# A change to a kernel

A Trainium2 kernel in Tile for eight cores. Each change is traced through the code before it is run; then its result is given, and at the end why.

## The inputs

From the reference program:

~~~python
D_MODEL = 1024
BATCH = 1
SEQ = 2048
DEPTH = 1
N_Q_HEADS = 16
N_KV_HEADS = 2
HEAD_DIM = 64
Q_GROUP = N_Q_HEADS // N_KV_HEADS
ATTN_WIDTH = N_Q_HEADS * HEAD_DIM
KV_WIDTH = N_KV_HEADS * HEAD_DIM
WINDOW = 128
BLOCK = 128
NEG_INF = -1e30
NUM_BUCKETS = 32
MAX_DISTANCE = 128
POOL_WINDOWS = (2, 4, 8, 16)
N_POOL_GROUPS = 4
POOL_WIDTH = D_MODEL
POOL_GROUP_WIDTH = POOL_WIDTH // N_POOL_GROUPS
DEEPNORM_ALPHA = (2 * DEPTH) ** 0.25
DEEPNORM_BETA = (8 * DEPTH) ** -0.25
LN_EPS = 1e-5
SPLITS = (ATTN_WIDTH, KV_WIDTH, KV_WIDTH, ATTN_WIDTH, POOL_WIDTH, POOL_WIDTH, D_MODEL, D_MODEL)
IN_WIDTH = sum(SPLITS)
kernel_name = "hybrid_swa_sink_pool_deepnorm_adaln"
_drawn_inputs = setup_float32
def setup_float32(seed: int = 0) -> dict:
    key = jax.random.key(0)
    ks = jax.random.split(key, 16)
    f32 = jnp.float32
    n = lambda k, shape: jax.random.normal(k, shape, f32)
    return {
        "x": n(ks[0], (BATCH, SEQ, D_MODEL)),
        "c": n(ks[1], (BATCH, D_MODEL)),
        "rel_bias": 0.5 * n(ks[2], (NUM_BUCKETS, N_Q_HEADS)),
        "w_ada": 0.1 * D_MODEL ** -0.5 * n(ks[3], (DEPTH, D_MODEL, 3 * D_MODEL)),
        "b_ada": 0.01 * n(ks[4], (DEPTH, 3 * D_MODEL)),
        "w_in": D_MODEL ** -0.5 * n(ks[5], (DEPTH, D_MODEL, IN_WIDTH)),
        "sinks": n(ks[6], (DEPTH, N_Q_HEADS)),
        "w_pool_mix": POOL_GROUP_WIDTH ** -0.5 * n(ks[7], (DEPTH, N_POOL_GROUPS, POOL_GROUP_WIDTH, POOL_GROUP_WIDTH)),
        "pool_scale": 1.0 + 0.1 * n(ks[8], (DEPTH, POOL_WIDTH)),
        "w_attn_proj": DEEPNORM_BETA * ATTN_WIDTH ** -0.5 * n(ks[9], (DEPTH, ATTN_WIDTH, D_MODEL)),
        "w_pool_proj": DEEPNORM_BETA * POOL_WIDTH ** -0.5 * n(ks[10], (DEPTH, POOL_WIDTH, D_MODEL)),
        "w_out": DEEPNORM_BETA * D_MODEL ** -0.5 * n(ks[11], (DEPTH, D_MODEL, D_MODEL)),
        "ln_gain": 1.0 + 0.02 * n(ks[12], (DEPTH, D_MODEL)),
        "ln_bias": 0.02 * n(ks[13], (DEPTH, D_MODEL)),
    }
def setup_float32(seed=0):
    import zlib
    import numpy as np
    out = dict(_drawn_inputs(seed))
    spreads = {}
    factors = {'c': 4.439,
     'rel_bias': 8.0,
     'w_ada': 4.447,
     'b_ada': 8.0,
     'sinks': 8.0,
     'pool_scale': 7.063,
     'w_attn_proj': 3.191,
     'ln_gain': 2.89,
     'ln_bias': 2.747}
    for name, (base, spread) in spreads.items():
        noise = np.random.default_rng([zlib.crc32(name.encode()), seed]).standard_normal(out[name].shape)
        drawn = base * np.exp(spread * noise) if base else spread * noise
        out[name] = __import__('jax').numpy.asarray(drawn.astype(out[name].dtype))
    for name, factor in factors.items():
        out[name] = (out[name] * factor).astype(out[name].dtype)
    return out
def setup_inputs():
    return {k: jnp.asarray(v).astype(jnp.bfloat16) for k, v in setup_float32(0).items()}
~~~

## The kernel

This version passes the check below.

~~~python
import math
import ml_dtypes
import numpy as np
from concourse import bass, mybir
from concourse.libnrt import (
    PhysicalAddress,
    get_dma_mask_from_physical,
    logical_to_physical_core_id,
)
F32 = mybir.dt.float32
BF16 = mybir.dt.bfloat16
U16 = mybir.dt.uint16
ACT = mybir.ActivationFunctionType
ALU = mybir.AluOpType
D = 1024
KC = 8
H = 16
ALPHA = 2.0 ** 0.25
EPS = 1e-5
BIG = 1e30
NWIN = 11
PIECES = ((0, 64), (64, 64), (128, 64), (192, 32), (224, 32))
NP = len(PIECES)
class InOrder:
    def __init__(self, tc, engine):
        self._tc = tc
        self._engine = engine
    def __getattr__(self, name):
        call = getattr(self._engine, name)
        def issue(*args, **kwargs):
            return self._tc.keep_in_program_order(call(*args, **kwargs))
        return issue
WINDOWS = (2, 4, 8, 16)
AXES = ("core_a", "core_b", "hbm")
def input_shard_spec():
    return {
        "w_ada": (None, None, AXES),
        "b_ada": (None, AXES),
    }
def _bucket(dist):
    d = np.maximum(dist, 1).astype(np.float32)
    large = 16 + (np.log(d / np.float32(16)) / np.float32(math.log(128 / 16)) * np.float32(16)).astype(np.int32)
    large = np.minimum(large, 31)
    return np.where(dist < 16, dist, large)
def _constants():
    m = np.arange(256)
    onehot = -(np.arange(32)[:, None] == _bucket(m % 128)[None, :]).astype(np.float32)
    i = np.arange(128)
    upper = (i[None, :] > i[:, None]).astype(np.float32)
    consts = np.zeros((128, 128 * 4), np.float32)
    half = 0.5 * (i[:, None] % 64 == i[None, :] % 64)
    quart = 0.25 * (i[:, None] % 32 == i[None, :] % 32)
    pairs = np.concatenate([half, half * np.where(i[:, None] < 64, 1.0, -1.0), quart], axis=1).astype(np.float32)
    consts[:, 0:128] = np.eye(128)
    consts[:, 128:256] = upper
    consts[:, 256:384] = upper.T
    consts[:, 384:512] = 1.0 - upper.T
    perpid = np.zeros((8, 66), np.float32)
    for p in range(8):
        for g, w in enumerate(WINDOWS):
            t = np.arange(16)
            perpid[p, g * 16:(g + 1) * 16] = w / np.minimum(t + 1, w) if p == 0 else 1.0
        perpid[p, 64] = 0.0 if p == 0 else 1.0
        perpid[p, 65] = BIG if p == 0 else 0.0
    return (
        onehot.astype(ml_dtypes.bfloat16),
        consts.astype(ml_dtypes.bfloat16),
        upper.astype(np.uint16),
        perpid,
        pairs,
    )
def kernel(tc, ins, outs):
    nc = tc.nc
    pe, act, dve, pool, sp = (InOrder(tc, e) for e in (nc.tensor, nc.scalar, nc.vector, nc.gpsimd, nc.sync))
    out = outs[0]
    x, c, rel_bias = ins["x"], ins["c"], ins["rel_bias"]
    w_in = ins["w_in"][0]
    onehot_np, consts_np, upper_np, perpid_np, pairs_np = _constants()
    onehot_d = nc.inline_tensor(onehot_np, name="k_onehot")
    consts_d = nc.inline_tensor(consts_np, name="k_consts")
    upper_d = nc.inline_tensor(upper_np, name="k_upper")
    perpid_d = nc.inline_tensor(perpid_np, name="k_perpid")
    pairs_d = nc.inline_tensor(pairs_np, name="k_pairs")
    import contextlib
    es = contextlib.ExitStack()
    with es:
        sb = es.enter_context(tc.sbuf_pool(name="sb", bufs=1))
        ps = es.enter_context(tc.psum_pool(name="ps", bufs=1))
        def T(shape, dt, name, **kw):
            return sb.tile(shape, dt, name=name, **kw)
        PO = tc.keep_in_program_order
        warm = T([1, 1], F32, "warm")
        nc.vector.memset(warm[:], 0.0)
        nc.scalar.activation(warm[:], warm[:], ACT.Tanh)
        c_sb = T([128, 8], BF16, "c_sb")
        nc.sync.dma_start(c_sb[:], c[0, :].rearrange("(p j) -> p j", j=8))
        wada = T([128, 8, 384], BF16, "wada", tag="tm")
        wada_v = ins["w_ada"][0].rearrange("(p j) n -> p j n", j=8)
        for i in range(2):
            nc.sync.dma_start(wada[:, 4 * i:4 * i + 4, :], wada_v[:, 4 * i:4 * i + 4, :])
        onehot = T([32, 256], BF16, "onehot")
        nc.scalar.dma_start(onehot[:], onehot_d[:, :])
        rb = T([32, H], BF16, "rb")
        nc.scalar.dma_start(rb[:], rel_bias[:, :])
        bada = T([128, 3], BF16, "bada")
        with nc.allow_non_contiguous_dma(reason="small vector"):
            nc.scalar.dma_start(bada[:], ins["b_ada"][0, :].rearrange("(f p) -> p f", p=128))
        consts = T([128, 4, 128], BF16, "consts")
        nc.scalar.dma_start(consts[:], consts_d[:, :].rearrange("p (a b) -> p a b", a=4))
        ident = consts[:, 0, :]
        mgt = consts[:, 1, :]
        mTp = consts[:, 2, :]
        mTc = consts[:, 3, :]
        pid = nc.sync.partition_id()
        xt = T([128, 3, D], BF16, "xt")
        x0 = x[0]
        nc.sync.dma_start(xt[:, 1:3, :], x0[bass.ds(pid * 256, 256), :].rearrange("(t p) d -> p t d", p=128))
        nc.sync.dma_start(xt[:, 0, :], x0[bass.ds(((pid * 2 + 15) % 16) * 128, 128), :])
        w_kv = T([128, 8, 256], BF16, "w_kv")
        perpid = T([128, 66], F32, "perpid")
        upper = T([128, 128], U16, "upper")
        sinks = T([128, H], BF16, "sinks")
        nc.scalar.dma_start(sinks[:], ins["sinks"][0:1, :].to_broadcast([128, H]))
        flag = perpid[:, 64:65]
        negflag = perpid[:, 65:66]
        def wtile(name):
            return sb.tile([128, 8, 512], BF16, name=name, tag="win", bufs=NWIN)
        class W:
            def __init__(self, name, src):
                v = src.rearrange("(k p) n -> p k n", p=128)
                self.v = v
                self.name = name
                self.h = []
            def load(self, i, pieces=1):
                t = wtile(self.name)
                self.h.append(t)
                n = 512 // pieces
                for q in range(pieces):
                    PO(nc.sync.dma_start(t[:, :, q * n:(q + 1) * n], self.v[:, :, i * 512 + q * n:i * 512 + (q + 1) * n]))
            def col(self, k, c0, n=128):
                return self.h[c0 // 512][:, k, c0 % 512:c0 % 512 + n]
        th_c = T([128, 8], F32, "th_c")
        silc = T([128, 8], F32, "silc")
        silb = T([128, 8], BF16, "silb")
        act.activation(th_c[:], c_sb[:], ACT.Tanh, scale=0.5)
        dve.scalar_tensor_tensor(silc[:], th_c[:], 1.0, c_sb[:], ALU.add, ALU.mult)
        dve.tensor_scalar(silb[:], silc[:], 0.5, None, ALU.mult)
        negb1 = T([128, H, 128], BF16, "negb1")
        def bias_block(jb):
            bp = ps.tile([128, 32, H], F32, name="bias_ps", tag="s", bufs=2)
            for jj in range(32):
                j = jb * 32 + jj
                pe.matmul(bp[:, jj, :], onehot[:, 128 - j:256 - j], rb[:], start=True, stop=True)
            return bp
        def bias_evac(jb, bp):
            src = bp[:].rearrange("p j h -> p h j")
            dst = negb1[:, :, jb * 32:(jb + 1) * 32]
            if jb:
                act.copy(dst, src)
            else:
                dve.tensor_copy(dst, src)
        bias_evac(0, bias_block(0))
        mod_ps = ps.tile([128, 3], F32, name="mod_ps", tag="g", bufs=3)
        for f in range(3):
            for j in range(8):
                pe.matmul(mod_ps[:, f:f + 1], wada[:, j, f * 128:(f + 1) * 128], silb[:, j:j + 1], start=(j == 0), stop=(j == 7))
        mine = T([128, 3], F32, "mine")
        dve.tensor_tensor(mine[:], mod_ps[:], bada[:], ALU.add)
        every = T([128, 8, 3], F32, "every")
        w_q = W("w_q", w_in[:, 0:1024])
        w_ag = W("w_ag", w_in[:, 1280:2304])
        w_pin = W("w_pin", w_in[:, 2304:3328])
        w_pg = W("w_pg", w_in[:, 3328:4352])
        w_ma = W("w_ma", w_in[:, 4352:5376])
        w_mp = W("w_mp", w_in[:, 5376:6400])
        w_ap = W("w_ap", ins["w_attn_proj"][0])
        w_pp = W("w_pp", ins["w_pool_proj"][0])
        w_out = W("w_out", ins["w_out"][0])
        with tc.collective(replica_groups=[list(range(8))], shared_outs=[every[:]], sems=1) as cc:
            (recv,) = cc.sems
            cc.remote_dma_broadcast_einops(every[:], mine[:], remote_sem=recv, repeat="R p f -> S p R f")
            PO(nc.gpsimd.tensor_copy(w_kv[:, 0, 0:1], mine[:, 0:1]))
            cc.wait_inc(recv, 16, acquire=[every[:]])
        nc.sync.dma_start(w_kv[:], w_in[:, 1024:1280].rearrange("(k p) n -> p k n", p=128))
        w_q.load(0, 2)
        PO(nc.sync.dma_start(perpid[:], perpid_d[bass.ds(pid, 1), :].to_broadcast([128, 66])))
        PO(nc.sync.dma_start(upper[:], upper_d[:, :]))
        w_q.load(1, 2)
        for wt in (w_ag, w_pin):
            wt.load(0)
            wt.load(1)
        wmix = T([128, 4, 2, 256], BF16, "wmix")
        sp.dma_start(wmix[:], ins["w_pool_mix"][0].rearrange("g (a p) n -> p g a n", p=128))
        pscale_b = T([128, 8], BF16, "pscale_b")
        with nc.allow_non_contiguous_dma(reason="small vector"):
            sp.dma_start(pscale_b[:], ins["pool_scale"][0, :].rearrange("(k p) -> p k", p=128))
        for wt in (w_pg, w_ma, w_mp):
            wt.load(0)
            wt.load(1)
        for i in range(2):
            w_ap.load(i)
            w_pp.load(i)
        gain = T([128, 512], BF16, "gain")
        lnb = T([128, 512], BF16, "lnb")
        for hf in range(2):
            hs = slice(hf * 512, (hf + 1) * 512)
            sp.dma_start(gain[hf * 64:(hf + 1) * 64, :], ins["ln_gain"][0:1, hs].to_broadcast([64, 512]))
            sp.dma_start(lnb[hf * 64:(hf + 1) * 64, :], ins["ln_bias"][0:1, hs].to_broadcast([64, 512]))
        gain4 = T([128, 256], BF16, "gain4")
        lnb4 = T([128, 256], BF16, "lnb4")
        for hf in range(4):
            hs = slice(hf * 256, (hf + 1) * 256)
            sp.dma_start(gain4[hf * 32:(hf + 1) * 32, :], ins["ln_gain"][0:1, hs].to_broadcast([32, 256]))
            sp.dma_start(lnb4[hf * 32:(hf + 1) * 32, :], ins["ln_bias"][0:1, hs].to_broadcast([32, 256]))
        pairs = T([128, 3, 128], F32, "pairs")
        sp.dma_start(pairs[:], pairs_d[:, :].rearrange("p (a b) -> p a b", a=3))
        w_out.load(0)
        w_out.load(1)
        ev = every[:].rearrange("p r f -> p (r f)")
        negsink = T([128, H], F32, "negsink")
        dve.tensor_scalar(negsink[:], sinks[:], -1.0, None, ALU.mult)
        bias_evac(1, bias_block(1))
        xT = T([128, KC, 384], BF16, "xT", tag="xp")
        for kp in range(4):
            pt = ps.tile([128, 2, 384], BF16, name="xT_ps", tag="s", bufs=2)
            for a in range(2):
                for t in (1, 2, 0):
                    pe.transpose(pt[:, a, t * 128:(t + 1) * 128], xt[:, t, (2 * kp + a) * 128:(2 * kp + a + 1) * 128], ident)
            if kp % 2:
                act.copy(xT[:, 2 * kp:2 * kp + 2, :], pt[:])
            else:
                dve.tensor_copy(xT[:, 2 * kp:2 * kp + 2, :], pt[:])
        b2 = bias_block(2)
        b3 = bias_block(3)
        kk = T([128, 2, 384], BF16, "kk")
        vv = T([128, 3, 128], BF16, "vv")
        ones = T([128, 128], BF16, "ones")
        pool.memset(ones[:], 1.0)
        scol = T([128, 8], F32, "scol")
        dve.tensor_scalar(scol[:], ev[:, 8:16], 1.0, None, ALU.add)
        uT = T([128, KC, 384], BF16, "uT")
        for k in range(KC):
            if k % 3 == 2:
                act.activation(uT[:, k, :], xT[:, k, :], ACT.Identity, bias=ev[:, k:k + 1], scale=scol[:, k:k + 1])
            else:
                dve.tensor_scalar(uT[:, k, :], xT[:, k, :], scol[:, k:k + 1], ev[:, k:k + 1], ALU.mult, ALU.add)
        k_ps = ps.tile([128, 384], F32, name="k_ps", tag="g", bufs=3)
        for k in range(KC):
            pe.matmul(k_ps[:], w_kv[:, k, 0:128], uT[:, k, :], start=(k == 0), stop=(k == 7))
        for g in range(2):
            act.copy(kk[0:64, g, :], k_ps[g * 64:(g + 1) * 64, :])
            dve.tensor_copy(kk[64:128, g, :], k_ps[g * 64:(g + 1) * 64, :])
        v_ps = ps.tile([128, 3, 128], F32, name="v_ps", tag="g", bufs=3)
        for t in range(3):
            for k in range(KC):
                pe.matmul(v_ps[:, t, :], uT[:, k, t * 128:(t + 1) * 128], w_kv[:, k, 128:256], start=(k == 0), stop=(k == 7))
        dve.tensor_scalar(vv[:], v_ps[:], 0.5, None, ALU.mult)
        bias_evac(2, b2)
        bias_evac(3, b3)
        negb0 = T([128, H, 128], BF16, "negb0")
        mfl = T([128, 128], BF16, "mfl")
        pool.tensor_scalar(mfl[:], mgt, negflag, None, ALU.mult)
        for hh in range(2):
            hs = slice(hh * 8, hh * 8 + 8)
            pool.tensor_tensor(negb0[:, hs, :], negb1[:, hs, :], mfl[:].unsqueeze(1).to_broadcast([128, 8, 128]), ALU.add)
        qT = T([128, 8, 256], BF16, "qT", tag="qy")
        sga = T([128, 8, 256], BF16, "sga")
        sgp = T([128, 8, 256], BF16, "sgp")
        tm = T([128, 8, 2, 256], F32, "tm")
        pin = T([128, 8, 272], BF16, "pin", tag="xp")
        pooled = T([128, 8, 256], BF16, "pooled")
        gaT = T([128, 8, 256], BF16, "gaT")
        gpT = T([128, 8, 256], BF16, "gpT")
        pscale = T([128, 8], F32, "pscale")
        def dense_mm(wt, cp):
            pt = ps.tile([128, 2, 256], F32, name="dense_ps", tag="g", bufs=3)
            for a in range(2):
                for k in range(KC):
                    pe.matmul(pt[:, a, :], wt.col(k, cp * 256 + a * 128), uT[:, k, 128:384], start=(k == 0), stop=(k == 7))
            return pt
        def u_q(cp):
            pt = dense_mm(w_q, cp)
            return lambda: act.mul(qT[:, 2 * cp:2 * cp + 2, :], pt[:], -0.125)
        def u_gate(wl, dst, cp):
            pt = dense_mm(wl, cp)
            def evac():
                tg = sb.tile([128, 2, 256], F32, name="tg", tag="tg", bufs=2)
                act.activation(tg[:], pt[:], ACT.Tanh, scale=0.5)
                dve.scalar_tensor_tensor(dst[:, 2 * cp:2 * cp + 2, :], tg[:], 1.0, pt[:], ALU.add, ALU.mult)
            return evac
        def u_m(wl, which, cp):
            pt = dense_mm(wl, cp)
            return lambda: act.activation(tm[:, 2 * cp:2 * cp + 2, which, :], pt[:], ACT.Tanh, scale=0.5)
        def u_pin(gi):
            pts = []
            for ch in (2 * gi, 2 * gi + 1):
                pt = ps.tile([128, 272], F32, name="pin_ps", tag="g", bufs=3)
                for k in range(KC):
                    pe.matmul(pt[:], w_pin.col(k, ch * 128), uT[:, k, 112:384], start=(k == 0), stop=(k == 7))
                pts.append(pt)
                act.copy(pin[:, ch, :], pt[:])
            def evac():
                two = pin[:, 2 * gi:2 * gi + 2, :]
                pool.tensor_scalar(two[:, :, 0:16], two[:, :, 0:16], flag, None, ALU.mult)
                w = 1
                lo = 0
                src = two
                while w < WINDOWS[gi]:
                    nxt = sb.tile([128, 2, 272], F32, name="ptree", tag="ptree", bufs=2)
                    pool.tensor_tensor(nxt[:, :, lo + w:272], src[:, :, lo + w:272], src[:, :, lo:272 - w], ALU.add)
                    lo += w
                    w *= 2
                    src = nxt
                corr = perpid[:, gi * 16:(gi + 1) * 16].unsqueeze(1).to_broadcast([128, 2, 16])
                pool.tensor_tensor(src[:, :, 16:32], src[:, :, 16:32], corr, ALU.mult)
                pool.tensor_scalar(src[:, :, 16:272], src[:, :, 16:272], 1.0 / w, None, ALU.mult)
                pool.tensor_tensor(pooled[:, 2 * gi:2 * gi + 2, :], src[:, :, 16:272], two[:, :, 16:272], ALU.subtract)
            return evac
        def mix(gi):
            pt = ps.tile([128, 2, 256], F32, name="mix_ps", tag="g", bufs=3)
            for a in range(2):
                for b in range(2):
                    pe.matmul(pt[:, a, :], wmix[:, gi, b, a * 128:(a + 1) * 128], pooled[:, 2 * gi + b, :], start=(b == 0), stop=(b == 1))
            for a in range(2):
                oc = 2 * gi + a
                dve.scalar_tensor_tensor(gpT[:, oc, :], pt[:, a, :], pscale[:, oc:oc + 1], sgp[:, oc, :], ALU.mult, ALU.mult)
        st_ = {}
        def A(b, g, half):
            if half == 0:
                st_[(b, g)] = (
                    sb.tile([128, 8], F32, name="negm", tag="negm", bufs=3),
                    sb.tile([128, 8], F32, name="rsum", tag="rsum", bufs=3),
                    sb.tile([128, 8], F32, name="ske", tag="ske", bufs=3),
                    sb.tile([128, 8, 128], BF16, name="P", tag="P", bufs=3),
                )
            negm, rsum, ske, P = st_[(b, g)]
            negb = negb0 if b == 0 else negb1
            sp_ = ps.tile([128, 2, 2, 256], F32, name="s_ps", tag="s", bufs=2)
            for pr in range(2):
                for e in range(2):
                    hp = slice(e * 64, (e + 1) * 64)
                    pe.matmul(sp_[:, e, pr, :], qT[hp, g * 4 + half * 2 + pr, b * 128:(b + 1) * 128], kk[hp, g, b * 128:b * 128 + 256], start=True, stop=True)
            def post():
                dve.copy_predicated(sp_[:, :, :, 128:256], upper[:].unsqueeze(1).unsqueeze(1).to_broadcast([128, 2, 2, 128]), sp_[:, :, :, 0:128])
                nS = sb.tile([128, 4, 128], F32, name="nS", tag="nS", bufs=2)
                for a in range(4):
                    hl = half * 4 + a
                    h = g * 8 + hl
                    dve.tensor_tensor_reduce(out=nS[:, a, :], in0=sp_[:, a % 2, a // 2, 128:256], in1=negb[:, h, :], scale=1.0, scalar=negsink[:, h:h + 1], op0=ALU.add, op1=ALU.min, accum_out=negm[:, hl:hl + 1])
                    act.activation(P[:, hl, :], nS[:, a, :], ACT.Exp, bias=negm[:, hl:hl + 1], scale=-1.0, accum_out=rsum[:, hl:hl + 1])
                if half:
                    sk = sb.tile([128, 8], F32, name="sk", tag="sk", bufs=2)
                    dve.tensor_tensor(sk[:], negm[:], negsink[:, g * 8:(g + 1) * 8], ALU.subtract)
                    act.activation(ske[:], sk[:], ACT.Exp)
            return post
        def N(b, g):
            negm, rsum, ske, P = st_[(b, g)]
            def post():
                den = sb.tile([128, 8], F32, name="den", tag="den", bufs=2)
                dve.tensor_tensor(den[:], rsum[:], ske[:], ALU.add)
                rden = sb.tile([128, 8], F32, name="rden", tag="rden", bufs=2)
                dve.reciprocal(rden[:], den[:])
                for hl in range(8):
                    dve.tensor_scalar(P[:, hl, :], P[:, hl, :], rden[:, hl:hl + 1], None, ALU.mult)
            return post
        PT_t = {}
        def TR(b, g):
            P = st_[(b, g)][3]
            pt = ps.tile([128, 8, 128], BF16, name="pt_ps", tag="pt", bufs=1)
            for hl in range(8):
                pe.transpose(pt[:, hl, :], P[:, hl, :], ident)
            def post():
                PTp = sb.tile([128, 8, 128], BF16, name="PTp", tag="PTp", bufs=2)
                PTc = sb.tile([128, 8, 128], BF16, name="PTc", tag="PTc", bufs=2)
                dve.tensor_tensor(PTp[:], pt[:], mTp.unsqueeze(1).to_broadcast([128, 8, 128]), ALU.mult)
                dve.tensor_tensor(PTc[:], pt[:], mTc.unsqueeze(1).to_broadcast([128, 8, 128]), ALU.mult)
                PT_t[(b, g)] = (PTp, PTc)
            return post
        def V(b, g):
            PTp, PTc = PT_t[(b, g)]
            av = ps.tile([128, 4, 128], F32, name="av_ps", tag="g", bufs=3)
            for n, (tt, PT) in enumerate(((b, PTp), (b + 1, PTc))):
                for e in range(2):
                    pe.matmul(av[e * 64:(e + 1) * 64, :, :], vv[:, tt, g * 64:(g + 1) * 64], PT[:, e::2, :], start=(n == 0), stop=(n == 1))
            return lambda: dve.tensor_tensor(gaT[:, g * 4:(g + 1) * 4, b * 128:(b + 1) * 128], av[:], sga[:, g * 4:(g + 1) * 4, b * 128:(b + 1) * 128], ALU.mult)
        gcol = T([128, 8], F32, "gcol")
        gdiag = sb.tile([128, 8, 128], BF16, name="gdiag", tag="PTp", bufs=2)
        gbc = T([128, D], BF16, "gbc")
        def gate_diag():
            pool.tensor_scalar(gcol[:], ev[:, 16:24], 1.0, 0.5 / ALPHA, ALU.add, ALU.mult)
            pool.tensor_tensor(gdiag[:], ident.unsqueeze(1).to_broadcast([128, 8, 128]), gcol[:].unsqueeze(2).to_broadcast([128, 8, 128]), ALU.mult)
            pool.tensor_scalar(pscale[:], pscale_b[:], 0.5, None, ALU.mult)
        def gate_mm(i):
            gp = ps.tile([128, 4, 128], F32, name="gate_ps", tag="g", bufs=3)
            pe.matmul(gp[:], ones[:], gdiag[:, 4 * i:4 * i + 4, :], start=True, stop=True)
            return lambda: act.copy(gbc[:, i * 512:(i + 1) * 512], gp[:].rearrange("p a b -> p (a b)"))
        ag = lambda i: u_gate(w_ag, sga, i)
        pg = lambda i: u_gate(w_pg, sgp, i)
        ma = lambda i: u_m(w_ma, 0, i)
        mp = lambda i: u_m(w_mp, 1, i)
        plan = [
            (lambda: u_q(0), []),
            (lambda: u_q(1), []),
            (lambda: u_q(2), [lambda: A(0, 0, 0)]),
            (lambda: u_q(3), [lambda: A(0, 0, 1)]),
            (lambda: ag(0), [lambda: A(1, 0, 0)]),
            (lambda: ag(1), [lambda: N(0, 0), lambda: gate_mm(0), lambda: gate_mm(1)]),
            (lambda: ag(2), [lambda: A(1, 0, 1)]),
            (lambda: ag(3), [lambda: A(0, 1, 0)]),
            (lambda: u_pin(0), [lambda: N(1, 0)]),
            (lambda: u_pin(1), [lambda: A(0, 1, 1)]),
            (lambda: u_pin(2), [lambda: TR(0, 0)]),
            (lambda: u_pin(3), [lambda: A(1, 1, 0)]),
            (lambda: pg(0), [lambda: V(0, 0), lambda: N(0, 1)]),
            (lambda: pg(1), [lambda: A(1, 1, 1)]),
            (lambda: pg(2), [lambda: TR(1, 0)]),
            (lambda: pg(3), [lambda: V(1, 0), lambda: N(1, 1)]),
            (lambda: ma(0), [lambda: TR(0, 1)]),
            (lambda: ma(1), [lambda: V(0, 1)]),
            (lambda: ma(2), [lambda: TR(1, 1)]),
            (lambda: ma(3), [lambda: V(1, 1)]),
        ]
        pending = None
        for unit, extra in plan:
            if pending is not None:
                pending()
            posts = [e() for e in extra]
            nxt = unit()
            for p in posts:
                p()
            pending = nxt
            if unit is plan[1][0]:
                gate_diag()
        for i in range(4):
            nxt = mp(i)
            pending()
            mix(i)
            pending = nxt
        pending()
        eps_t = T([128, 1], F32, "eps_t")
        dve.memset(eps_t[:], EPS / (ALPHA * ALPHA))
        one_t = T([128, 1], F32, "one_t")
        dve.memset(one_t[:], 1.0)
        warm2 = T([128, 1], F32, "warm2")
        act.activation(warm2[:], tm[:, 7, 1, 255:256], ACT.Sqrt, bias=one_t[:], scale=0.0)
        for hf in range(2):
            for k in range(KC):
                pool.tensor_tensor(w_out.h[hf][:, k, :], w_out.h[hf][:, k, :], gbc[:, hf * 512:(hf + 1) * 512], ALU.mult)
        yT = T([128, 8, 256], BF16, "yT", tag="qy")
        rcv, osb = [], []
        for q, (t0, n) in enumerate(PIECES):
            r_t = sb.tile([128, 8, 8 * n], BF16, name="rcv", tag="win", bufs=NWIN)
            pool.memset(r_t[:].rearrange("p r d -> p (r d)").bitcast(mybir.dt.uint32), 0)
            rcv.append(r_t)
            osb.append(T([128, 8 * n], BF16, f"osb{q}"))
        group = [list(range(8))]
        def proj(t0, n, dcs):
            ts = slice(t0, t0 + n)
            for dc in dcs:
                pp = ps.tile([128, 2, n], F32, name="proj_ps", tag="g", bufs=3)
                for w, (wt, src) in enumerate(((w_ap, gaT), (w_pp, gpT))):
                    for k in range(KC):
                        pe.matmul(pp[:, w, :], wt.col(k, dc * 128), src[:, k, ts], start=(k == 0), stop=(k == 7))
                y2 = sb.tile([128, 2, n], F32, name="y2", tag="y2", bufs=2)
                dve.scalar_tensor_tensor(y2[:], tm[:, dc, :, ts], 1.0, pp[:], ALU.add, ALU.mult)
                dve.tensor_tensor(yT[:, dc, ts], y2[:, 0, :], y2[:, 1, :], ALU.add)
        def z_mm(q):
            t0, n = PIECES[q]
            parts = 128 // n
            w = 8 * n
            t, r0 = t0 // 128, t0 % 128
            zp = ps.tile([128, w], F32, name="z_ps", tag="s", bufs=2)
            for k in range(-1, KC):
                for hf in range(parts):
                    if k < 0:
                        lhs, rhs = ident[:, r0:r0 + n], xt[:, 1 + t, hf * w:(hf + 1) * w]
                    else:
                        lhs, rhs = yT[:, k, t0:t0 + n], w_out.col(k, hf * w, w)
                    pe.matmul(zp[hf * n:(hf + 1) * n, :], lhs, rhs, start=(k < 0), stop=(k == 7))
            return zp
        def ln_stats(q, zp):
            n = PIECES[q][1]
            st = sb.tile([128, 6], F32, name="st", tag="st", bufs=2)
            dve.bn_stats(st[:], zp[:])
            mv = sb.tile([128, 3], F32, name="mv", tag="mv", bufs=2)
            dve.bn_aggr(mv[:, 0:2], st[:])
            tp = ps.tile([128, 3], F32, name="stat_ps", tag="pt", bufs=1)
            if n == 64:
                pe.matmul(tp[:, 0:2], pairs[:, 0, :], mv[:, 0:2], start=True, stop=True)
                pe.matmul(tp[:, 2:3], pairs[:, 1, :], mv[:, 0:1], start=True, stop=True)
            else:
                dve.tensor_tensor(mv[:, 2:3], mv[:, 0:1], mv[:, 0:1], ALU.mult)
                pe.matmul(tp[:], pairs[:, 2, :], mv[:], start=True, stop=True)
            return tp
        def ln_apply(q, zp, tp):
            n = PIECES[q][1]
            w = 8 * n
            ts_ = sb.tile([128, 3], F32, name="stat", tag="stat", bufs=2)
            dve.tensor_copy(ts_[:], tp[:])
            std = sb.tile([128, 1], F32, name="std", tag="std", bufs=2)
            var = sb.tile([128, 1], F32, name="var", tag="var", bufs=2)
            if n == 64:
                dve.scalar_tensor_tensor(var[:], ts_[:, 2:3], ts_[:, 2:3], ts_[:, 1:2], ALU.mult, ALU.add)
                act.activation(std[:], var[:], ACT.Sqrt, bias=eps_t[:], scale=1.0)
            else:
                t1 = sb.tile([128, 1], F32, name="t1", tag="t1", bufs=2)
                dve.scalar_tensor_tensor(t1[:], ts_[:, 0:1], ts_[:, 0:1], ts_[:, 2:3], ALU.mult, ALU.subtract)
                dve.scalar_tensor_tensor(var[:], t1[:], 0.0, ts_[:, 1:2], ALU.min, ALU.subtract)
                act.activation(std[:], var[:], ACT.Sqrt, bias=eps_t[:], scale=-1.0)
            o1 = sb.tile([128, w], F32, name="o1", tag="tg", bufs=2)
            dve.scalar_tensor_tensor(o1[:], zp[:], ts_[:, 0:1], (gain if n == 64 else gain4)[:], ALU.subtract, ALU.mult)
            rstd = sb.tile([128, 1], F32, name="rstd", tag="rstd", bufs=2)
            dve.reciprocal(rstd[:], std[:])
            dve.scalar_tensor_tensor(osb[q][:], o1[:], rstd[:], (lnb if n == 64 else lnb4)[:], ALU.mult, ALU.add)
            send(q)
        def send(q):
            dst = rcv[q][:]
            sem = tcc.sems[q]
            for arm in tc.SwitchCoreId([mybir.EngineType.Pool], n=128):
                rank = arm.logical % 8
                base = arm.logical - rank
                phys = [logical_to_physical_core_id(base + r, arm.node_id_4) for r in range(8)]
                if rank == 0:
                    if q == 0:
                        tcc.wait_entry_barrier(synchronizes=[r[:] for r in rcv])
                    total = sum(bin(get_dma_mask_from_physical(phys[r], phys[0])).count("1") for r in range(1, 8))
                    tcc.wait_inc(sem, total, acquire=[dst])
                else:
                    pa = PhysicalAddress.from_phys(phys[0], node_id=arm.node_id_4)
                    tcc.remote_dma(
                        dst[:, rank, :], osb[q][:], remote_sem=sem, pid=pa.pnc, routing_id=pa.rid,
                        dma_engine_mask=get_dma_mask_from_physical(phys[rank], phys[0]),
                    )
            t0, n = PIECES[q]
            parts = 128 // n
            ov = out[0].rearrange("(r t) (h d) -> h t r d", r=8, h=parts)[:, t0:t0 + n]
            for hf in range(parts):
                sp.dma_start(ov[hf, :, 0, :], osb[q][hf * n:(hf + 1) * n, :])
            for hf in range(parts):
                eng = act if q == NP - 1 and hf % 2 else sp
                eng.dma_start(ov[hf, :, 1:8, :], rcv[q][hf * n:(hf + 1) * n, 1:8, :])
        with tc.collective(replica_groups=group, shared_outs=[r[:] for r in rcv], sems=NP) as tcc:
            proj(0, 128, range(8))
            proj(128, 64, range(0, 2))
            z0 = z_mm(0)
            proj(128, 64, range(2, 3))
            s0 = ln_stats(0, z0)
            proj(128, 64, range(3, 4))
            ln_apply(0, z0, s0)
            z1 = z_mm(1)
            proj(128, 64, range(4, 5))
            s1 = ln_stats(1, z1)
            proj(128, 64, range(5, 8))
            ln_apply(1, z1, s1)
            proj(192, 64, range(0, 2))
            z2 = z_mm(2)
            proj(192, 64, range(2, 3))
            s2 = ln_stats(2, z2)
            proj(192, 64, range(3, 4))
            ln_apply(2, z2, s2)
            proj(192, 64, range(4, 8))
            z3 = z_mm(3)
            z4 = z_mm(4)
            s3 = ln_stats(3, z3)
            ln_apply(3, z3, s3)
            s4 = ln_stats(4, z4)
            ln_apply(4, z4, s4)
~~~

## The check

Each version is built for the chip and then run in the instruction-level simulator with its race detector on. The run must end, and the outputs must be finite and agree with the reference within bounds. A version can fail by a data race, a semaphore race, a deadlock, NaN or inf, wrong values, a read of memory that it has not written, or a refusal by the build. The simulator fills memory that was never written with NaN and refuses most reads of bytes that still belong to an earlier tile. Tile gives a tile its slot at its first write; tiles of one tag take their slots in the order in which the code first writes them, while other ready work may be reordered; a deadlock over slots is found when the kernel is built.

## Change 1, to the kernel above

~~~diff
--- before.py
+++ after.py
@@ -89,6 +89,12 @@
         def T(shape, dt, name, **kw):
             return sb.tile(shape, dt, name=name, **kw)
         PO = tc.keep_in_program_order
+        idle = T([128, 512], BF16, "idle")
+        nc.vector.memset(idle[:], 0.0)
+        def keep_warm(n):
+            for _ in range(n):
+                wp = ps.tile([128, 512], F32, name="warm_ps", tag="pt", bufs=1)
+                pe.matmul(wp[:], idle[:, 0:128], idle[:], start=True, stop=True)
         warm = T([1, 1], F32, "warm")
         nc.vector.memset(warm[:], 0.0)
         nc.scalar.activation(warm[:], warm[:], ACT.Tanh)
@@ -155,10 +161,11 @@
         def bias_evac(jb, bp):
             src = bp[:].rearrange("p j h -> p h j")
             dst = negb1[:, :, jb * 32:(jb + 1) * 32]
-            if jb:
+            if jb % 2:
                 act.copy(dst, src)
             else:
                 dve.tensor_copy(dst, src)
+        keep_warm(8)
         bias_evac(0, bias_block(0))
         mod_ps = ps.tile([128, 3], F32, name="mod_ps", tag="g", bufs=3)
         for f in range(3):
@@ -219,19 +226,20 @@
         ev = every[:].rearrange("p r f -> p (r f)")
         negsink = T([128, H], F32, "negsink")
         dve.tensor_scalar(negsink[:], sinks[:], -1.0, None, ALU.mult)
-        bias_evac(1, bias_block(1))
-        xT = T([128, KC, 384], BF16, "xT", tag="xp")
-        for kp in range(4):
-            pt = ps.tile([128, 2, 384], BF16, name="xT_ps", tag="s", bufs=2)
-            for a in range(2):
-                for t in (1, 2, 0):
-                    pe.transpose(pt[:, a, t * 128:(t + 1) * 128], xt[:, t, (2 * kp + a) * 128:(2 * kp + a + 1) * 128], ident)
-            if kp % 2:
-                act.copy(xT[:, 2 * kp:2 * kp + 2, :], pt[:])
-            else:
-                dve.tensor_copy(xT[:, 2 * kp:2 * kp + 2, :], pt[:])
-        b2 = bias_block(2)
-        b3 = bias_block(3)
+        for jb in range(1, 4):
+            bias_evac(jb, bias_block(jb))
+            keep_warm(1)
+        xts = []
+        for kp in range(2):
+            pt = ps.tile([128, 4, 512], BF16, name="xT_ps", tag="s", bufs=2)
+            for t0, t1 in ((1, 3), (0, 1)):
+                for a in range(4):
+                    for t in range(t0, t1):
+                        pe.transpose(pt[:, a, t * 128:(t + 1) * 128], xt[:, t, (4 * kp + a) * 128:(4 * kp + a + 1) * 128], ident)
+                if kp == 0:
+                    keep_warm(1)
+            xts.append(pt)
+        keep_warm(4)
         kk = T([128, 2, 384], BF16, "kk")
         vv = T([128, 3, 128], BF16, "vv")
         ones = T([128, 128], BF16, "ones")
@@ -240,10 +248,11 @@
         dve.tensor_scalar(scol[:], ev[:, 8:16], 1.0, None, ALU.add)
         uT = T([128, KC, 384], BF16, "uT")
         for k in range(KC):
-            if k % 3 == 2:
-                act.activation(uT[:, k, :], xT[:, k, :], ACT.Identity, bias=ev[:, k:k + 1], scale=scol[:, k:k + 1])
+            src = xts[k // 4][:, k % 4, 0:384]
+            if k % 2:
+                act.activation(uT[:, k, :], src, ACT.Identity, bias=ev[:, k:k + 1], scale=scol[:, k:k + 1])
             else:
-                dve.tensor_scalar(uT[:, k, :], xT[:, k, :], scol[:, k:k + 1], ev[:, k:k + 1], ALU.mult, ALU.add)
+                dve.tensor_scalar(uT[:, k, :], src, scol[:, k:k + 1], ev[:, k:k + 1], ALU.mult, ALU.add)
         k_ps = ps.tile([128, 384], F32, name="k_ps", tag="g", bufs=3)
         for k in range(KC):
             pe.matmul(k_ps[:], w_kv[:, k, 0:128], uT[:, k, :], start=(k == 0), stop=(k == 7))
@@ -255,8 +264,6 @@
             for k in range(KC):
                 pe.matmul(v_ps[:, t, :], uT[:, k, t * 128:(t + 1) * 128], w_kv[:, k, 128:256], start=(k == 0), stop=(k == 7))
         dve.tensor_scalar(vv[:], v_ps[:], 0.5, None, ALU.mult)
-        bias_evac(2, b2)
-        bias_evac(3, b3)
         negb0 = T([128, H, 128], BF16, "negb0")
         mfl = T([128, 128], BF16, "mfl")
         pool.tensor_scalar(mfl[:], mgt, negflag, None, ALU.mult)
@@ -267,7 +274,7 @@
         sga = T([128, 8, 256], BF16, "sga")
         sgp = T([128, 8, 256], BF16, "sgp")
         tm = T([128, 8, 2, 256], F32, "tm")
-        pin = T([128, 8, 272], BF16, "pin", tag="xp")
+        pin = T([128, 8, 272], BF16, "pin")
         pooled = T([128, 8, 256], BF16, "pooled")
         gaT = T([128, 8, 256], BF16, "gaT")
         gpT = T([128, 8, 256], BF16, "gpT")
@@ -280,25 +287,31 @@
             return pt
         def u_q(cp):
             pt = dense_mm(w_q, cp)
-            return lambda: act.mul(qT[:, 2 * cp:2 * cp + 2, :], pt[:], -0.125)
+            def evac():
+                act.mul(qT[:, 2 * cp:2 * cp + 2, :], pt[:], -0.125)
+            return evac
         def u_gate(wl, dst, cp):
             pt = dense_mm(wl, cp)
             def evac():
                 tg = sb.tile([128, 2, 256], F32, name="tg", tag="tg", bufs=2)
                 act.activation(tg[:], pt[:], ACT.Tanh, scale=0.5)
-                dve.scalar_tensor_tensor(dst[:, 2 * cp:2 * cp + 2, :], tg[:], 1.0, pt[:], ALU.add, ALU.mult)
+                return lambda: dve.scalar_tensor_tensor(dst[:, 2 * cp:2 * cp + 2, :], tg[:], 1.0, pt[:], ALU.add, ALU.mult)
             return evac
         def u_m(wl, which, cp):
             pt = dense_mm(wl, cp)
-            return lambda: act.activation(tm[:, 2 * cp:2 * cp + 2, which, :], pt[:], ACT.Tanh, scale=0.5)
+            def evac():
+                act.activation(tm[:, 2 * cp:2 * cp + 2, which, :], pt[:], ACT.Tanh, scale=0.5)
+            return evac
         def u_pin(gi):
             pts = []
+            wpin = sb.tile([128, 2, 256], BF16, name="wpin", tag="wpin", bufs=2)
             for ch in (2 * gi, 2 * gi + 1):
                 pt = ps.tile([128, 272], F32, name="pin_ps", tag="g", bufs=3)
                 for k in range(KC):
                     pe.matmul(pt[:], w_pin.col(k, ch * 128), uT[:, k, 112:384], start=(k == 0), stop=(k == 7))
                 pts.append(pt)
                 act.copy(pin[:, ch, :], pt[:])
+                act.mul(wpin[:, ch % 2, :], pt[:, 16:272], float(WINDOWS[gi]))
             def evac():
                 two = pin[:, 2 * gi:2 * gi + 2, :]
                 pool.tensor_scalar(two[:, :, 0:16], two[:, :, 0:16], flag, None, ALU.mult)
@@ -313,17 +326,18 @@
                     src = nxt
                 corr = perpid[:, gi * 16:(gi + 1) * 16].unsqueeze(1).to_broadcast([128, 2, 16])
                 pool.tensor_tensor(src[:, :, 16:32], src[:, :, 16:32], corr, ALU.mult)
-                pool.tensor_scalar(src[:, :, 16:272], src[:, :, 16:272], 1.0 / w, None, ALU.mult)
-                pool.tensor_tensor(pooled[:, 2 * gi:2 * gi + 2, :], src[:, :, 16:272], two[:, :, 16:272], ALU.subtract)
+                pool.tensor_tensor(pooled[:, 2 * gi:2 * gi + 2, :], src[:, :, 16:272], wpin[:], ALU.subtract)
             return evac
         def mix(gi):
             pt = ps.tile([128, 2, 256], F32, name="mix_ps", tag="g", bufs=3)
             for a in range(2):
                 for b in range(2):
                     pe.matmul(pt[:, a, :], wmix[:, gi, b, a * 128:(a + 1) * 128], pooled[:, 2 * gi + b, :], start=(b == 0), stop=(b == 1))
-            for a in range(2):
-                oc = 2 * gi + a
-                dve.scalar_tensor_tensor(gpT[:, oc, :], pt[:, a, :], pscale[:, oc:oc + 1], sgp[:, oc, :], ALU.mult, ALU.mult)
+            def post():
+                for a in range(2):
+                    oc = 2 * gi + a
+                    dve.scalar_tensor_tensor(gpT[:, oc, :], pt[:, a, :], pscale[:, oc:oc + 1], sgp[:, oc, :], ALU.mult, ALU.mult)
+            return post
         st_ = {}
         def A(b, g, half):
             if half == 0:
@@ -389,11 +403,15 @@
         def gate_diag():
             pool.tensor_scalar(gcol[:], ev[:, 16:24], 1.0, 0.5 / ALPHA, ALU.add, ALU.mult)
             pool.tensor_tensor(gdiag[:], ident.unsqueeze(1).to_broadcast([128, 8, 128]), gcol[:].unsqueeze(2).to_broadcast([128, 8, 128]), ALU.mult)
-            pool.tensor_scalar(pscale[:], pscale_b[:], 0.5, None, ALU.mult)
         def gate_mm(i):
             gp = ps.tile([128, 4, 128], F32, name="gate_ps", tag="g", bufs=3)
             pe.matmul(gp[:], ones[:], gdiag[:, 4 * i:4 * i + 4, :], start=True, stop=True)
             return lambda: act.copy(gbc[:, i * 512:(i + 1) * 512], gp[:].rearrange("p a b -> p (a b)"))
+        def w_out_scale(k0, k1):
+            def post():
+                for k in range(k0, k1):
+                    dve.tensor_tensor(w_out.h[1][:, k, :], w_out.h[1][:, k, :], gbc[:, 512:1024], ALU.mult)
+            return post
         ag = lambda i: u_gate(w_ag, sga, i)
         pg = lambda i: u_gate(w_pg, sgp, i)
         ma = lambda i: u_m(w_ma, 0, i)
@@ -404,7 +422,7 @@
             (lambda: u_q(2), [lambda: A(0, 0, 0)]),
             (lambda: u_q(3), [lambda: A(0, 0, 1)]),
             (lambda: ag(0), [lambda: A(1, 0, 0)]),
-            (lambda: ag(1), [lambda: N(0, 0), lambda: gate_mm(0), lambda: gate_mm(1)]),
+            (lambda: ag(1), [lambda: N(0, 0)]),
             (lambda: ag(2), [lambda: A(1, 0, 1)]),
             (lambda: ag(3), [lambda: A(0, 1, 0)]),
             (lambda: u_pin(0), [lambda: N(1, 0)]),
@@ -415,44 +433,46 @@
             (lambda: pg(1), [lambda: A(1, 1, 1)]),
             (lambda: pg(2), [lambda: TR(1, 0)]),
             (lambda: pg(3), [lambda: V(1, 0), lambda: N(1, 1)]),
-            (lambda: ma(0), [lambda: TR(0, 1)]),
-            (lambda: ma(1), [lambda: V(0, 1)]),
+            (lambda: ma(0), [lambda: TR(0, 1), lambda: gate_mm(0)]),
+            (lambda: ma(1), [lambda: V(0, 1), lambda: gate_mm(1)]),
             (lambda: ma(2), [lambda: TR(1, 1)]),
             (lambda: ma(3), [lambda: V(1, 1)]),
+            (lambda: mp(0), [lambda: w_out_scale(0, 4)]),
+            (lambda: mp(1), [lambda: mix(0), lambda: w_out_scale(4, 8)]),
+            (lambda: mp(2), [lambda: mix(1)]),
+            (lambda: mp(3), [lambda: mix(2)]),
         ]
         pending = None
         for unit, extra in plan:
-            if pending is not None:
-                pending()
+            late = pending() if pending is not None else None
             posts = [e() for e in extra]
-            nxt = unit()
+            pending = unit()
             for p in posts:
                 p()
-            pending = nxt
+            if late is not None:
+                late()
             if unit is plan[1][0]:
                 gate_diag()
-        for i in range(4):
-            nxt = mp(i)
-            pending()
-            mix(i)
-            pending = nxt
-        pending()
+        for gi in range(4):
+            pool.tensor_scalar(pscale[:, 2 * gi:2 * gi + 2], pscale_b[:, 2 * gi:2 * gi + 2], 0.5 / WINDOWS[gi], None, ALU.mult)
         eps_t = T([128, 1], F32, "eps_t")
         dve.memset(eps_t[:], EPS / (ALPHA * ALPHA))
         one_t = T([128, 1], F32, "one_t")
         dve.memset(one_t[:], 1.0)
+        for k in range(KC):
+            pool.tensor_tensor(w_out.h[0][:, k, :], w_out.h[0][:, k, :], gbc[:, 0:512], ALU.mult)
+        mix3 = mix(3)
+        pending()
+        mix3()
         warm2 = T([128, 1], F32, "warm2")
         act.activation(warm2[:], tm[:, 7, 1, 255:256], ACT.Sqrt, bias=one_t[:], scale=0.0)
-        for hf in range(2):
-            for k in range(KC):
-                pool.tensor_tensor(w_out.h[hf][:, k, :], w_out.h[hf][:, k, :], gbc[:, hf * 512:(hf + 1) * 512], ALU.mult)
         yT = T([128, 8, 256], BF16, "yT", tag="qy")
-        rcv, osb = [], []
+        rcv = []
         for q, (t0, n) in enumerate(PIECES):
             r_t = sb.tile([128, 8, 8 * n], BF16, name="rcv", tag="win", bufs=NWIN)
-            pool.memset(r_t[:].rearrange("p r d -> p (r d)").bitcast(mybir.dt.uint32), 0)
+            flat = r_t[:].rearrange("p r d -> p (r d)").bitcast(mybir.dt.uint32)
+            (dve if q == 2 else pool).memset(flat, 0)
             rcv.append(r_t)
-            osb.append(T([128, 8 * n], BF16, f"osb{q}"))
         group = [list(range(8))]
         def proj(t0, n, dcs):
             ts = slice(t0, t0 + n)
@@ -484,7 +504,7 @@
             dve.bn_stats(st[:], zp[:])
             mv = sb.tile([128, 3], F32, name="mv", tag="mv", bufs=2)
             dve.bn_aggr(mv[:, 0:2], st[:])
-            tp = ps.tile([128, 3], F32, name="stat_ps", tag="pt", bufs=1)
+            tp = ps.tile([128, 3], F32, name="stat_ps", tag="g", bufs=3)
             if n == 64:
                 pe.matmul(tp[:, 0:2], pairs[:, 0, :], mv[:, 0:2], start=True, stop=True)
                 pe.matmul(tp[:, 2:3], pairs[:, 1, :], mv[:, 0:1], start=True, stop=True)
@@ -511,7 +531,7 @@
             dve.scalar_tensor_tensor(o1[:], zp[:], ts_[:, 0:1], (gain if n == 64 else gain4)[:], ALU.subtract, ALU.mult)
             rstd = sb.tile([128, 1], F32, name="rstd", tag="rstd", bufs=2)
             dve.reciprocal(rstd[:], std[:])
-            dve.scalar_tensor_tensor(osb[q][:], o1[:], rstd[:], (lnb if n == 64 else lnb4)[:], ALU.mult, ALU.add)
+            dve.scalar_tensor_tensor(rcv[q][:, 0, :], o1[:], rstd[:], (lnb if n == 64 else lnb4)[:], ALU.mult, ALU.add)
             send(q)
         def send(q):
             dst = rcv[q][:]
@@ -528,40 +548,36 @@
                 else:
                     pa = PhysicalAddress.from_phys(phys[0], node_id=arm.node_id_4)
                     tcc.remote_dma(
-                        dst[:, rank, :], osb[q][:], remote_sem=sem, pid=pa.pnc, routing_id=pa.rid,
+                        dst[:, rank, :], dst[:, 0, :], remote_sem=sem, pid=pa.pnc, routing_id=pa.rid,
                         dma_engine_mask=get_dma_mask_from_physical(phys[rank], phys[0]),
                     )
             t0, n = PIECES[q]
             parts = 128 // n
             ov = out[0].rearrange("(r t) (h d) -> h t r d", r=8, h=parts)[:, t0:t0 + n]
             for hf in range(parts):
-                sp.dma_start(ov[hf, :, 0, :], osb[q][hf * n:(hf + 1) * n, :])
-            for hf in range(parts):
                 eng = act if q == NP - 1 and hf % 2 else sp
-                eng.dma_start(ov[hf, :, 1:8, :], rcv[q][hf * n:(hf + 1) * n, 1:8, :])
+                eng.dma_start(ov[hf], rcv[q][hf * n:(hf + 1) * n])
         with tc.collective(replica_groups=group, shared_outs=[r[:] for r in rcv], sems=NP) as tcc:
             proj(0, 128, range(8))
             proj(128, 64, range(0, 2))
             z0 = z_mm(0)
-            proj(128, 64, range(2, 3))
+            proj(128, 64, range(2, 4))
             s0 = ln_stats(0, z0)
-            proj(128, 64, range(3, 4))
+            proj(128, 64, range(4, 6))
             ln_apply(0, z0, s0)
             z1 = z_mm(1)
-            proj(128, 64, range(4, 5))
+            proj(128, 64, range(6, 8))
             s1 = ln_stats(1, z1)
-            proj(128, 64, range(5, 8))
+            proj(192, 64, range(0, 2))
             ln_apply(1, z1, s1)
-            proj(192, 64, range(0, 2))
             z2 = z_mm(2)
-            proj(192, 64, range(2, 3))
+            proj(192, 64, range(2, 5))
             s2 = ln_stats(2, z2)
-            proj(192, 64, range(3, 4))
+            proj(192, 64, range(5, 8))
             ln_apply(2, z2, s2)
-            proj(192, 64, range(4, 8))
             z3 = z_mm(3)
             z4 = z_mm(4)
             s3 = ln_stats(3, z3)
+            s4 = ln_stats(4, z4)
             ln_apply(3, z3, s3)
-            s4 = ln_stats(4, z4)
             ln_apply(4, z4, s4)
~~~

### Trace

1. The diff in order.
   - New `idle` and `keep_warm`: `warm_ps` tiles on PSUM tag `pt`.
   - `bias_evac` alternates by `jb % 2`. Bias blocks 1 to 3 are evacuated at once.
   - `xT` in SBUF is removed. `xT_ps` becomes `[128, 4, 512]` BF16 on tag `s`, and `uT` is computed straight from PSUM.
   - `pin` loses tag `xp`.
   - Evacuations may now return a late closure. `u_pin` gains `wpin`, and the 1/w multiply goes.
   - `mix` returns a post. `gate_diag` loses its `pscale` line. `w_out_scale` is new.
   - The plan gains four `mp` rows, three of them with mixes. `gate_mm` moves to `ma`.
   - After the loop: `pscale` written per group, `w_out.h[0]` scaled on Pool, `mix(3)`.
   - `osb` is removed; `rcv[q][:, 0, :]` takes its place. `stat_ps` moves to tag `g`. The tail is reordered.

2. PSUM space. `s_ps` is 2*2*256*4 = 4096 bytes, two banks. The new `xT_ps` is 4*512*2 = 4096 bytes, also two. Tag `s` holds 2*2 = 4 banks, `g` 3, and `pt` 1 (`warm_ps` 512*4 = 2048). The total is 8 of 8, so it fits.

3. SBUF. Added: `idle` 1024 bytes, `wpin` 2*1024 = 2048, `pin` 8*272*2 = 4352. Removed: the `xp` slot of 8*384*2 = 6144 and `osb` of 3*1024 + 2*512 = 4096. The net is negative.

4. Warm matmuls. `idle` is memset whole before `pe.matmul(wp[:], idle[:, 0:128], idle[:], start=True, stop=True)`. The output is 512 fp32, one bank. Nobody reads it, and each next owner of `pt` is written by TensorE, in order. `TR` later overwrites it with transposes. This closes.

5. Can the bias and transpose tiles exhaust tag `s`? Blocks 0 to 3 are each evacuated in the next line, so `xts[0]` and `xts[1]` take slots whose readers have already been issued. Both stay until the eight `uT` instructions; the next `s` tile is `A(0, 0, 0)`, after them. Each `a` sits at a 1024-byte step, so no transpose crosses a bank, and its runs are even. Columns 384 to 511 stay unwritten, and `[:, k % 4, 0:384]` does not read them.

6. Does `uT` make a bank collision? k=0 (VectorE) and k=1 (ScalarE) read a=0 and a=1 of one bank. The Trainium skill's PSUM page says two engines on the same bank and quadrant raise an error, reads included. Tile orders same-bank accesses of two engines within one tensor, so the pair is serialized. bf16 reads from PSUM are legal at element alignment.

7. Pool arithmetic. `wpin = w * pt` in BF16 is exactly w times the rounded value, w being 2, 4, 8 or 16. `pooled` is therefore w times its old self, and `0.5 / WINDOWS[gi]` in `pscale` undoes it; group gi covers columns 2*gi and 2*gi+1, matching `oc = 2 * gi + a`. The values agree, provided `pscale` holds them when read.

8. Slots of tag `g` in the plan. At `ma(0)`: `pg(3)` still held by its late closure, `gate_ps`, and the new dense tile, three. At `pg(3)`: `pg(2)`, `av` and the new one, three. At `u_pin(0)`: `ag(3)` plus two `pin_ps`, three. At `mp(1)`: `mix_ps` and the dense tile, since the `mp(0)` evacuation was issued first. No fourth tile is demanded before a release.

9. Who writes `pscale` before `mix` reads it? The reader is `dve.scalar_tensor_tensor(gpT[:, oc, :], pt[:, a, :], pscale[:, oc:oc + 1], sgp[:, oc, :], ALU.mult, ALU.mult)`, now inside `post`. The old writer, `pool.tensor_scalar(pscale[:], pscale_b[:], 0.5, None, ALU.mult)`, ran in `gate_diag`, called after the second plan row. That line is deleted. The only remaining writer is `pool.tensor_scalar(pscale[:, 2 * gi:2 * gi + 2], ...)` under `for gi in range(4):`, which stands at the indentation of the plan loop itself, after it.

10. The plan loop by hand. At row `mp(1)`: `posts = [e() for e in extra]` calls `mix(0)`, issuing its four matmuls; `unit()` issues `mp(1)`; then `for p in posts: p()` runs the mix post, reading `pscale[:, 0:1]` and `pscale[:, 1:2]`. Row `mp(2)` does the same with columns 2 and 3, and row `mp(3)` with 4 and 5. Only then does the loop end and the first write of `pscale` get traced. `mix(3)`, columns 6 and 7, comes after its write and is fine.

11. Can scheduling put the write first? Dependencies follow the order of the code: a read followed by a write of the same bytes is write-after-read, so the Pool write would wait for the VectorE read. In addition `dve` and `pool` keep program order on their own queues. No wait can hand the later value to `mix(0)`. The tile has no earlier write in any line, and it gets its slot only at a first write. So six columns of `pscale` are read with nothing in them, on every schedule; simulated, those bytes are NaN or an earlier owner's.

12. The remaining places. `gbc` columns 512 to 1023 come from the post of `gate_mm(1)` in row `ma(1)`, before `w_out_scale(0, 4)` in row `mp(0)`. `gate_mm(0)` in row `ma(0)` precedes the Pool scaling of `w_out.h[0]`. `pooled` group 3 is issued in row `pg(0)`, before `mix(3)`.

13. The tail. `s3` and `s4` hold two `g` tiles with no `proj` after them, and `s2` leaves two `g` slots for three projections that release as they go. `mv` and `st` have two buffers, enough for s3 and s4. Each `rcv[q]` is memset before its `[:, 0, :]` is written; senders target `dst[:, rank, :]` with rank at least 1, so the local row is disjoint from arrivals.

14. Weighing. Space, slots, banks and the tail close. The one fault is the moved `pscale` write, which follows three of its four readers and is certain on every schedule. The unwritten read comes before any NaN it could carry into `gpT`, so the forecast is a read of memory never written, met first at the post of `mix(0)`.

Verdict before the run: it reads memory that it has not written, or goes out of bounds (chance of passing: 3 in 100).

### Result

The version read memory that it had not written, or went out of bounds.

~~~text
concourse.bass_interp.WorkerFailure: Worker process crashed during simulation: 1 (exit code 1), 2 (exit code 1), 3 (exit code 1), 4 (exit code 1), 5 (exit code 1), 6 (exit code 1), 7 (exit code 1), 8 (exit code 1)
Worker 1 raised RuntimeError: Attempt to read data for sbuf tensor pscale_497 (id: 66) accessed memory that's uninitialized
(The other workers' errors are in this exception's `raised`, and on stderr.)
~~~

## Trying a fix

Step 10 of the trace found this fault. The message's uninitialized sbuf tensor `pscale_497` is the tile `pscale`, which the post of `mix(0)` reads before the loop after the plan writes it. The repair needs all four per-group writes ahead of row `mp(1)`; `gate_diag`, where the old writer stood, supplies that.

~~~diff
--- before.py
+++ after.py
@@ -404,4 +404,6 @@
             pool.tensor_scalar(gcol[:], ev[:, 16:24], 1.0, 0.5 / ALPHA, ALU.add, ALU.mult)
             pool.tensor_tensor(gdiag[:], ident.unsqueeze(1).to_broadcast([128, 8, 128]), gcol[:].unsqueeze(2).to_broadcast([128, 8, 128]), ALU.mult)
+            for gi in range(4):
+                pool.tensor_scalar(pscale[:, 2 * gi:2 * gi + 2], pscale_b[:, 2 * gi:2 * gi + 2], 0.5 / WINDOWS[gi], None, ALU.mult)
         def gate_mm(i):
             gp = ps.tile([128, 4, 128], F32, name="gate_ps", tag="g", bufs=3)
@@ -454,6 +456,4 @@
             if unit is plan[1][0]:
                 gate_diag()
-        for gi in range(4):
-            pool.tensor_scalar(pscale[:, 2 * gi:2 * gi + 2], pscale_b[:, 2 * gi:2 * gi + 2], 0.5 / WINDOWS[gi], None, ALU.mult)
         eps_t = T([128, 1], F32, "eps_t")
         dve.memset(eps_t[:], EPS / (ALPHA * ALPHA))
~~~

All eight columns of `pscale` are now written after the second plan row, before any mix, with the factors that match `wpin`. `pscale_b` is loaded before the weights that wait for a slot, so Pool waits there as in the passing version. No tile or byte is added. `gdiag` now holds one `PTp` slot until `ma(1)`, but each `V` frees the other before the next `TR` post. The remaining risk is a hidden fault in the tail's sends from `rcv`. Chance of passing: 88 in 100.

The patched version passed the check.

The run confirms that the writes in `gate_diag` come early enough; the patched version was not run on a chip. The patch cures the fault. The cause's "needs all four per-group writes ahead of row `mp(1)`" asks too much: `mix(3)` alone reads columns 6 and 7, and its write already stood before it. The loop could also run anywhere between `gate_diag` and that row.

## Why change 1 failed

The rule comes from the stated check: a version can fail by a read of memory that it has not written. Tile derives dependencies from the accesses in code order, so a later write becomes one that follows the read. Before the change, `gate_diag` wrote the whole tile after the second row, and every `mix` ran after the plan loop.

The result on a chip could not be trusted either (inferred, not run). With this order `gpT` for groups 0 to 2 would be scaled by whatever those SBUF bytes held, and the output would be wrong unless they happened to hold the right values.

The trace in hindsight. The forecast was right. Steps 9 and 10 decided it, and both hold.

One slip of wording is in step 5: `bias_evac(jb, bias_block(jb))` fills and evacuates a block in one line, not "in the next line", and nothing turns on it.

Step 11's "NaN or an earlier owner's" was left open; the message settles it as uninitialized. The patched version passed with the slots and the tail as the change left them, which settles the doubts over both for this check.

To carry over. When a change moves a tile's only write later, or moves its readers into earlier rows of a plan, run the rows in order and check that the write is traced before the first read of each column.
